# A change to a kernel

A Trainium2 kernel in raw Bass. Each change is traced through the code before it is run; then its result is given, and at the end why.

## The inputs

From the reference program:

~~~python
D_MODEL = 1024
BATCH = 1
SEQ = 512
DEPTH = 1
A_HEADS = 8
A_HEAD_DIM = 128
A_WIDTH = A_HEADS * A_HEAD_DIM
IDX_HEADS = 8
IDX_DIM = 64
TOPK_MAX = 256
Q_BLOCK = 64
B_HEADS = 8
B_KEY_DIM = 128
B_VAL_DIM = 128
B_QK_WIDTH = B_HEADS * B_KEY_DIM
B_V_WIDTH = B_HEADS * B_VAL_DIM
CONV_WIDTH = 4
CHUNK = 64
ROPE_THETA = 500000.0
ROPE_FRACTION = 4
EPS = 1e-6
SPLIT_SIZES = (A_WIDTH, A_WIDTH, A_WIDTH, A_WIDTH,
               IDX_HEADS * IDX_DIM, IDX_DIM, IDX_HEADS,
               B_QK_WIDTH, B_QK_WIDTH, B_V_WIDTH, B_V_WIDTH, B_HEADS, B_HEADS,
               D_MODEL, D_MODEL)
D_IN = 4 * A_WIDTH + IDX_HEADS * IDX_DIM + IDX_DIM + IDX_HEADS + 2 * B_QK_WIDTH + 2 * B_V_WIDTH + 2 * B_HEADS + 2 * D_MODEL
kernel_name = "hybrid_dsa_gdn_gated_merge_block"
_drawn_inputs = setup_inputs
def setup_inputs(seed: int = 0) -> dict:
    key = jax.random.key(seed)
    ks = jax.random.split(key, 20)
    nrm = jax.random.normal
    d = D_MODEL
    conv_ch = 2 * B_QK_WIDTH + B_V_WIDTH
    dt = jnp.exp(jax.random.uniform(ks[10], (DEPTH, B_HEADS), minval=np.log(1e-3), maxval=np.log(1e-1)))
    return {
        "x": nrm(ks[0], (BATCH, SEQ, d), jnp.float32),
        "c": nrm(ks[1], (BATCH, d), jnp.float32),
        "positions": (jnp.arange(SEQ, dtype=jnp.int32)[None, :]
                      + jax.random.randint(ks[2], (BATCH, 1), 0, 1024, dtype=jnp.int32)),
        "w_ada": nrm(ks[3], (DEPTH, d, 3 * d), jnp.float32) * (0.5 * d ** -0.5),
        "b_ada": nrm(ks[4], (DEPTH, 3 * d), jnp.float32) * 0.01,
        "pre_norm_gain": 1.0 + 0.05 * nrm(ks[5], (DEPTH, d), jnp.float32),
        "post_norm_gain": 1.0 + 0.05 * nrm(ks[6], (DEPTH, d), jnp.float32),
        "w_in": nrm(ks[7], (DEPTH, d, D_IN), jnp.float32) * d ** -0.5,
        "idx_k_ln_gain": 1.0 + 0.05 * nrm(ks[8], (DEPTH, IDX_DIM), jnp.float32),
        "idx_k_ln_bias": 0.02 * nrm(ks[9], (DEPTH, IDX_DIM), jnp.float32),
        "dn_conv_w": nrm(ks[11], (DEPTH, CONV_WIDTH, conv_ch), jnp.float32) * CONV_WIDTH ** -0.5,
        "dn_a_log": jnp.log(jax.random.uniform(ks[12], (DEPTH, B_HEADS), minval=1.0, maxval=16.0)),
        "dn_dt_bias": dt + jnp.log(-jnp.expm1(-dt)),
        "dn_norm_gain": 1.0 + 0.05 * nrm(ks[13], (DEPTH, B_VAL_DIM), jnp.float32),
        "w_a_out": nrm(ks[14], (DEPTH, A_WIDTH, d), jnp.float32) * A_WIDTH ** -0.5,
        "w_b_out": nrm(ks[15], (DEPTH, B_V_WIDTH, d), jnp.float32) * B_V_WIDTH ** -0.5,
        "w_o": nrm(ks[16], (DEPTH, d, d), jnp.float32) * d ** -0.5,
    }
def setup_inputs(seed=0):
    import zlib
    import numpy as np
    out = dict(_drawn_inputs(seed))
    spreads = {}
    factors = {'b_ada': 3.62, 'idx_k_ln_gain': 4.176, 'idx_k_ln_bias': 6.978, 'dn_norm_gain': 2.752}
    for name, (base, spread) in spreads.items():
        noise = np.random.default_rng([zlib.crc32(name.encode()), seed]).standard_normal(out[name].shape)
        drawn = base * np.exp(spread * noise) if base else spread * noise
        out[name] = __import__('jax').numpy.asarray(drawn.astype(out[name].dtype))
    for name, factor in factors.items():
        out[name] = (out[name] * factor).astype(out[name].dtype)
    return out
~~~

## The kernel

This version passes the check below. Parts that the changes do not touch are left out, as marked.

~~~python
from contextlib import ExitStack
import numpy as np
import concourse.bass as bass
from concourse import mybir
ALU = mybir.AluOpType
ACT = mybir.ActivationFunctionType
AX_X = mybir.AxisListType.X
F32 = mybir.dt.float32
F32R = mybir.dt.float32r
BF16 = mybir.dt.bfloat16
I32 = mybir.dt.int32
P = 128
D = 1024
S = 512
KT = D // P
NT = S // P
HEADS = 8
HD = 128
IDX_HEADS, IDX_DIM = 8, 64
TOPK = min(256, S // 4)
CONV = 4
# ... lines 22 to 40 left out
SUB = 16
R_CONV, R_GAIN, R_BADA, R_C = 0, CONV * 24, CONV * 24 + 8, CONV * 24 + 24
R2_LNG, R2_LNB, R2_NG = 0, 1, 2
RING = 4
# ... lines 45 to 73 left out
def constants():
# ... lines 75 to 86 left out
    cols = np.zeros((P, 4 + SUB * SUB), np.float32)
    for n, (rot, group) in enumerate(((HD // 4, P), (IDX_DIM // 4, IDX_DIM))):
        half = rot // 2
# ... lines 90 to 95 left out
class Steps:
    def __init__(self, sem, steps):
        self.sem, self.steps, self.made = sem, list(steps), 0
        assert len(set(self.steps)) == len(self.steps)
    def at(self, step, h=0):
        return self.sem, h * len(self.steps) + (self.steps.index(step) + 1)
    def inc(self, step):
        assert self.steps[self.made % len(self.steps)] == step, (step, self.steps[self.made % len(self.steps)])
        self.made += 1
        return self.sem, 1
# ... lines 106 to 110 left out
def program(nc, ctx, x, c, positions, w_ada, b_ada, pre_gain, post_gain, w_in, ln_gain, ln_bias, conv_w, a_log,
            dt_bias, norm_gain, w_a_out, w_b_out, w_o, cst_in, cols_in, out):
    cursor = [-(-nc.sbuf_base // 64) * 64]
    def place(name, shape, dt=F32, at=None):
        size = int(np.prod(shape[1:])) * (2 if dt == BF16 else 4)
        size = -(-size // 64) * 64
        if at is None:
            at = cursor[0]
            cursor[0] += size
        assert at + size <= nc.sbuf_usable_end, (name, at + size, nc.sbuf_usable_end)
        where[name] = at
        return nc.alloc_sbuf_tensor_at(name, list(shape), dt, offset=at)
# ... lines 123 to 125 left out
    cols = place("cols", [P, 4 + SUB * SUB])
    pcol = place("pcol", [P, 2, P])
    small_cols = place("small_cols", [P, 64])
# ... lines 129 to 132 left out
    eps_k = place("eps_k", [P, 4])
# ... lines 134 to 137 left out
    h_hi = place("h_hi", [P, KT, S], F32R)
    h_lo = place("h_lo", [P, KT, S], F32R)
# ... lines 140 to 142 left out
    base = cursor[0]
# ... lines 144 to 183 left out
    zero = place("zero", [P, 4 * NT * (P // SUB) * (SUB * P + SUB) // P], at=where["kd"])
# ... lines 185 to 201 left out
    th_b = place("th_b", [P, S], at=where["score"])
    ysum = [place("ysum0", [P, S], at=where["tab_sin"]), place("ysum1", [P, S], at=where["tab_cos"])]
    gate = place("gate", [P, D], at=where["binv"])
    ada = [place("ada0", [P, D], at=where["diag"]), place("ada1", [P, D], at=where["tz"] + ROW)]
    x_res = place("x_res", [P, NT, D], at=where["h_hi"])
    out_sb = place("out_sb", [P, NT, D], at=where["h_lo"])
# ... lines 208 to 214 stand in the diff
    pos_i = place("pos_i", [P, S], I32, at=where["w_hi"])
    pos_f = place("pos_f", [P, S], at=where["w_hi"] + S * 4)
    prow = place("prow", [P, P], at=where["w_hi"] + 2 * S * 4)
    prow2 = place("prow2", [3, P], at=where["w_hi"] + 2 * S * 4 + P * 4)
    gc_dram = nc.dram_tensor("gc_rows", (HEADS, S), F32).ap()
    STEP = SUB * P + SUB
# ... lines 221 to 223 left out
    ps = ctx.enter_context(nc.psum_tensor("ps", [P, 8, S], F32))
    def bank(b):
        return ps[:, b, :]
    def tiles(ap):
        return ap.rearrange("p (i f) -> p i f", i=NT)
    ident, triu, ones = cst[:, C_ID, :], cst[:, C_TRIU, :], cst[:, C_ONES, :]
    def over_tiles(block):
        return cst[:, block:block + 1, :].to_broadcast([P, NT, P])
    G, GC, GL, BETA, EGC, EKD, EGL, NBEGC, HBETA, TMP, NBETA = range(11)
    SS, RK, RK2, LCOL, VCOL, KCOL, SSQ, RQ = range(8)
    def gh(slot, h, n=P):
        v = gsc[:, slot, :, h:h + 1]
        return v.to_broadcast([P, NT, n]) if n > 1 else v
# ... lines 237 to 242 left out
    def per_tile(ap, n=P):
        return ap.unsqueeze(2).to_broadcast([P, NT, n])
    def pcol_at(n, h):
        return pcol[:, 0, n + h:n + h + 1]
    def blk(i):
        return slice(i * P, (i + 1) * P)
    def upper(i):
        return slice(i * P + 64, (i + 1) * P)
    def keys(qt):
        return slice(SO[qt], SO[qt] + (qt + 1) * P)
    def sem(name):
# ... lines 254 to 261 stand in the diff
    s_raw = [sem(f"weights_loaded{s}") for s in range(RING)]
    s_gct, s_zero = sem("decay_rows_stored"), sem("inverse_tiles_zeroed")
    s_low = [sem(f"key_decay_loaded{h}") for h in range(HEADS)]
    s_pb = sem("query_decay_loaded")
    s_lst = [sem(f"lower_stored{h}") for h in range(HEADS)]
    s_blk = [sem("lower_blocks_loaded0"), sem("lower_blocks_loaded1")]
    s_inv = [sem("inverse_stored0"), sem("inverse_stored1")]
# ... lines 269 to 284 stand in the diff
                                    "gc", "dkd", "nbeta", "hbeta", "nbegc", "kx", "ksh", "kss", "kcc", "kE", "kO"])
    small_pool = steps("small_pool", ["ms", "rstd"])
    iq_act = steps("iq_act", ["q"])
    iq_dve = steps("iq_dve", ["sh", "ss", "ad"])
    iq_pool = steps("iq_pool", ["cc"])
    LOGITS = [(hd, qt) for hd in range(IDX_HEADS) for qt in (1, 2, 3)]
    logit_pe = steps("logit_pe", [f"l{hd}_{qt}" for hd, qt in LOGITS])
    logit_act = steps("logit_act", [f"r{hd}_{qt}" for hd, qt in LOGITS])
    logit_dve = steps("logit_dve", [f"s{hd}_{qt}" for hd, qt in LOGITS]
# ... lines 294 to 314 left out
    solve_pe = steps("solve_pe", ["kT", "Z16", "dU16", "Z32", "T16", "dU32", "qk", "Z64", "ssq", "T32", "dU64", "vT"])
    solve_act = steps("solve_act", ["kd", "T16", "T32", "ssq", "vb"])
# ... lines 317 to 320 left out
    scan_pool = steps("scan_pool", ["r2", "ms", "ms2", "rs", "f"])
# ... lines 322 to 327 left out
    attend_act = steps("attend_act", ["Vt", "e0", "e1", "e2", "e3", "pc0", "pc1", "pc2", "pc3", "hi"])
    attend_dve = steps("attend_dve", ["m0", "m1", "m2", "m3", "nb", "rc", "p0", "p1", "p2", "p3", "oa", "lo"])
# ... lines 330 to 335 left out
    norm_pool = steps("norm_pool", [f"{a}{t}" for t in range(NT) for a in ("ms", "rs")])
# ... lines 337 to 351 left out
    def _(sp):
        sp.dma_start(prow[R_CONV:R_CONV + 96, :], conv_w.rearrange("w (m p) -> (w m) p", p=P)).then_inc(s_rows, 16)
        sp.dma_start(prow[R_GAIN:R_GAIN + 8, :], pre_gain.rearrange("(m p) -> m p", p=P)).then_inc(s_rows, 16)
        sp.dma_start(prow[R_BADA:R_BADA + 16, :], b_ada[0:2 * D].rearrange("(m p) -> m p", p=P)).then_inc(s_rows, 16)
        sp.dma_start(prow[R_C:R_C + 8, :], c.rearrange("a (m p) -> (a m) p", p=P)).then_inc(s_rows, 16)
        sp.dma_start(cst[:, 0:1, :], cst_in[:, 0:1, :]).then_inc(s_rows, 16)
# ... lines 358 to 371 stand in the diff
            sp.dma_start(x_sb[:, i, :], x[blk(i), :]).then_inc(s_x[i], 16)
        for k in range(4, KT - 1):
            conditioning(k)
        sp.dma_start(cst[:, 1:, :], cst_in[:, 1:, :]).then_inc(s_cst, 16)
        sp.dma_start(small_cols[:, 48:56], a_log.rearrange("(a n) -> a n", a=1).to_broadcast([P, 8])).then_inc(s_sc, 16)
        sp.dma_start(small_cols[:, 56:64], dt_bias.rearrange("(a n) -> a n", a=1).to_broadcast([P, 8])).then_inc(s_sc, 16)
# ... lines 378 to 385 left out
        def load(q):
# ... lines 387 to 393 left out
            if q >= RING:
                sp.wait_ge(lo_made, q - RING + 1)
            sp.dma_start(raw[:, q % RING, :, :], src).then_inc(s_raw[q % RING], 16)
        def clear():
            sp.wait_ge(*pro_pool.at("zero"))
            for n in range(2):
                sp.dma_start(inv_dram[n].rearrange("(p f) -> p f", p=P), zero[:]).then_inc(s_zero, 16)
        def key_decay(h):
            sp.dma_start(L[:, h].rearrange("p i f -> p (i f)"), gc_dram[h:h + 1, :].to_broadcast([P, S])).then_inc(s_low[h], 16)
        def query_decay(h):
            if h >= 1:
                sp.wait_ge(*q_pool.at("qe", h - 1))
            sp.dma_start(P_b[:], gc_dram[h:h + 1, :].to_broadcast([P, S])).then_inc(s_pb, 16)
# ... lines 407 to 436 left out
        def gate_weights(k):
            if k == 0:
                sp.wait_ge(*attend_pe.at("pv", HEADS - 1))
                sp.wait_ge(*attend_dve.at("lo", HEADS - 1))
            if k >= 2:
                sp.wait_ge(*gate_dve.at(f"g{k - 2}"))
            sp.dma_start(ada[k % 2][:], w_ada[k * P:(k + 1) * P, 2 * D:3 * D]).then_inc(s_gada[k % 2], 16)
        def gate_rows():
            sp.wait_ge(*gate_dve.at(f"g{KT - 1}"))
            sp.dma_start(ada[0][:], b_ada[2 * D:3 * D].rearrange("(a n) -> a n", a=1).to_broadcast([P, D])).then_inc(s_bc, 16)
            sp.dma_start(ada[1][:], post_gain.rearrange("(a n) -> a n", a=1).to_broadcast([P, D])).then_inc(s_bc, 16)
# ... lines 448 to 451 left out
        for r in range(-13, N_ROUNDS + 8):
# ... lines 453 to 479 left out
            if r == R_MIX[7] + 6:
                unit_ready(sp, "GB", KT - 1)
                sp.dma_start(x_res[:], x.rearrange("(i p) d -> p i d", p=P)).then_inc(s_xres, 16)
        for t in range(NT):
            sp.wait_ge(*norm_dve.at(f"x{t}"))
            sp.dma_start(out[t * P:(t + 1) * P, :], out_sb[:, t, :]).then_inc(s_out, 16)
        sp.wait_ge(s_out, 16 * NT)
    @block.tensor
    def _(pe):
        def project(q, rhs_hi, rhs_lo, ks, m=P):
            slot, out_ap = q % RING, ps[0:m, q % PROJ_BANKS, :]
# ... lines 491 to 499 left out
        def h_rhs(k):
            return h_hi[:, k, :]
        def hl_rhs(k):
            return h_lo[:, k, :]
        def part(r):
            q, quarter = r // 4 + 2, r % 4
            kind = UNITS[q][0]
            if quarter == 0 and q >= PROJ_BANKS:
                take_wait(pe, q - PROJ_BANKS)
            ks = range(2 * quarter, 2 * quarter + 2)
            if kind == "BO":
                if quarter == 0 and UNITS[q][1] == 0:
                    pe.wait_ge(*scan_dve.at("olo", HEADS - 1))
                project(q, lambda k: ob_hi[:, k, :], lambda k: ob_lo[:, k, :], ks)
            elif kind == "AO":
                if UNITS[q][1] == 0:
                    for k in ks:
                        pe.wait_ge(*attend_dve.at("lo", k))
# ... lines 518 to 523 stand in the diff
            for k in ks:
                pe.wait_ge(s_ada[k], 16)
                for n in range(4):
                    mm = pe.matmul(bank(2 + n), cb[:, k, :], w_ada_sb[:, k, n * S:(n + 1) * S], start=(k == 0),
                                   stop=(k == KT - 1))
            return mm
        pe.wait_ge(*pro_dve.at("cb"))
# ... lines 531 to 556 stand in the diff
                for i in range(NT):
                    mm = pe.transpose(ps[:, 6, i * P:i * P + N_SMALL], smT[0:N_SMALL, blk(i)], ident[0:N_SMALL, 0:N_SMALL])
                mm.then_inc(*small_pe.inc("smT"))
            elif r == 6:
                pe.wait_ge(*small_dve.at("g"))
                g_all = gsc[:, G, :, :].rearrange("p i h -> p (i h)")
                pe.matmul(ps[:, 6, 0:NT * HEADS], triu, g_all, start=True, stop=True).then_inc(*small_pe.inc("gc"))
                pe.matmul(ps[:, 6, NT * HEADS:2 * NT * HEADS], ones, g_all, start=True, stop=True).then_inc(
                    *small_pe.inc("gl"))
                for i in range(NT):
                    mm = pe.matmul(ps[0:HEADS, 7, blk(i)], gsc[:, G, i, :], triu, start=True, stop=True)
                mm.then_inc(*small_pe.inc("gcT"))
                pe.wait_ge(*small_dve.at("kd1"))
                for i in range(NT):
                    mm = pe.transpose(ps[:, 5, blk(i)], kdup[:, i, :], ident)
                mm.then_inc(*small_pe.inc("kT"))
        def logits(r):
            for m, (hd, qt) in enumerate(LOGITS):
# ... lines 575 to 581 left out
                if m >= 2:
                    pe.wait_ge(*logit_act.at("r{}_{}".format(*LOGITS[m - 2])))
                n = (qt + 1) * P
                pe.matmul(ps[:, 6 + m % 2, 0:n], iq[:, hd // 2, blk(qt)], kpad[:, hd % 2, 0:n], start=True,
                          stop=True).then_inc(*logit_pe.inc(f"l{hd}_{qt}"))
        def gram(h):
# ... lines 588 to 594 left out
            for i in range(NT):
                mm = pe.matmul(ps[:, 5, blk(i)], kraw[:, h, blk(i)], kraw[:, h, blk(i)], start=True, stop=True)
            mm.then_inc(*gram_pe.inc("gram"))
        def solve(h, rel):
# ... lines 599 to 641 left out
            elif rel == 9:
# ... lines 643 to 652 left out
                mm.then_inc(*solve_pe.inc("ssq"))
# ... lines 654 to 658 left out
            elif rel == 12:
# ... lines 660 to 665 left out
                pe.wait_ge(*solve_act.at("ssq", h))
# ... lines 667 to 669 left out
        def scan(h, rel):
# ... lines 671 to 679 left out
            elif rel in (18, 21, 24):
                i = (rel - 15) // 3
                pe.wait_ge(*scan_dve.at(f"st{i - 1}", h))
                pe.matmul(ps[:, 7, P:2 * P], kraw[:, h, blk(i)], state[:, (i - 1) % 2, :], start=True, stop=True).then_inc(
# ... lines 684 to 712 left out
        def attend(h, rel):
            qk = qk2[h % 2]
            if rel == 0:
# ... lines 716 to 720 left out
                for i in range(NT):
                    mm = pe.transpose(ps[:, 5, blk(i)], vT[:, blk(i)], ident)
                mm.then_inc(*attend_pe.inc("Vt"))
            elif rel in (1, 2):
# ... lines 725 to 734 left out
                for qt in (0, 1) if rel == 1 else (2, 3):
                    n = (qt + 1) * P
                    pe.matmul(ps[:, SB[qt], 0:n], qk[:, 0, blk(qt)], qk[:, 1, 0:n], start=True, stop=True).then_inc(
                        *attend_pe.inc(f"s{qt}"))
            elif rel in (5, 6):
                for kt in (0, 1) if rel == 5 else (2, 3):
                    for qt in range(kt, NT):
                        if kt == 0:
                            pe.wait_ge(*attend_dve.at(f"p{qt}", h))
                        mm = pe.transpose(ps[:, SB[kt], blk(qt)], prob[:, SO[qt] + kt * P:SO[qt] + (kt + 1) * P], ident)
# ... lines 745 to 750 left out
                                   stop=(kt == NT - 1), skip_group_check=True)
                mm.then_inc(*attend_pe.inc("pv"))
        def gate_sum():
            pe.wait_ge(*gate_dve.at(f"g{KT - 1}"))
            pe.wait_ge(*attend_act.at("pc3", HEADS - 1))
            for n in range(2):
# ... lines 757 to 762 stand in the diff
                solve(h, r - R_DELTA[h])
            for h in range(HEADS):
                attend(h, r - R_ATT[h])
            for h in range(HEADS):
                if r == R_GRAM[h]:
                    gram(h)
            small(r)
# ... lines 770 to 776 stand in the diff
            pair = slice(1, 3) if g % 2 == 0 else slice(0, 4, 3)
            pe.wait_ge(hi_made, Q_OUT + 2 * g + 2)
            pe.wait_ge(lo_made, Q_OUT + 2 * g + 2)
            if g == 0:
                order = ([(t, k) for t in (1, 2, 3) for k in range(KT - 1)] + [(t, KT - 1) for t in (1, 2, 3)]
                         + [(0, k) for k in range(KT)])
# ... lines 783 to 786 left out
            for t, k in order:
# ... lines 788 to 791 left out
                pe.matmul(o_ap, y_hi[k][:, blk(t)], w_hi[:, pair, k, :], start=(k == 0), stop=False)
                pe.matmul(o_ap, y_hi[k][:, blk(t)], w_lo[:, pair, k, :], start=False, stop=False)
                mm = pe.matmul(o_ap, y_lo[k][:, blk(t)], w_hi[:, pair, k, :], start=False, stop=(k == KT - 1))
# ... lines 795 to 797 left out
                mm.then_inc(unit_done, 2)
    @block.scalar
    def _(act):
        def split(q, n=P):
            slot = q % RING
            act.wait_ge(s_raw[slot], (q // RING + 1) * 16 + (16 if slot == 0 else 0))
            if q == 0:
                act.wait_ge(*pro_act.at("cos"))
                act.wait_ge(*pro_act.at("sinI"))
            if q >= RING:
                act.wait_ge(unit_done, q - RING + 1)
            act.activation(w_hi[:, slot, :, 0:n], raw[:, slot, :, 0:n], ACT.Copy).then_inc(hi_made, 1)
        for i in range(NT):
            act.wait_ge(s_x[i], 16)
            if i > 0:
# ... lines 813 to 831 stand in the diff
        def small(r):
            if r == 0:
                unit_ready(act, "S", 0)
                act.activation(smT[0:N_SMALL, :], ps[0:N_SMALL, 0, :], ACT.Copy).then_inc(*small_act.inc("smT"))
            elif r == 1:
                act.wait_ge(*small_dve.at("sm"))
                act.activation(gsc[:, TMP, :, :], sm[:, :, SM_BETA:SM_BETA + HEADS], ACT.Tanh, scale=0.5).then_inc(
                    *small_act.inc("tanh"))
                act.wait_ge(*small_dve.at("az"))
                act.activation(gsc[:, EGC, :, :], gsc[:, EKD, :, :], ACT.Exp, scale=-1.0).then_inc(*small_act.inc("ab"))
                act.wait_ge(s_sc, 32)
                act.activation(small_cols[:, 48:56], small_cols[:, 48:56], ACT.Exp).then_inc(*small_act.inc("na"))
# ... lines 844 to 846 left out
            elif r == 6:
                act.wait_ge(*small_pe.at("gcT"))
                act.activation(gcT[:], ps[0:HEADS, 7, :], ACT.Copy).then_inc(*small_act.inc("gcT"))
# ... lines 850 to 853 left out
        def index_rows(r):
            for n in range(4):
                if r == ends_at("I", n):
                    unit_ready(act, "I", n)
                    act.wait_ge(s_zero, 2 * 16)
                    act.activation(iq[:, n, :], bank(unit_bank("I", n)), ACT.Copy).then_inc(*iq_act.inc("q"))
            for m, (hd, qt) in enumerate(LOGITS):
                if r != ends_at("I", hd // 2) + 4 + m % 6 // 2:
                    continue
                act.wait_ge(*logit_pe.at(f"l{hd}_{qt}"))
                if m >= 2:
                    act.wait_ge(*logit_dve.at("s{}_{}".format(*LOGITS[m - 2])))
                n = (qt + 1) * P
                act.activation(relu[:, m % 2, 0:n], ps[:, 6 + m % 2, 0:n], ACT.Relu, scale=IDX_DIM ** -0.5).then_inc(
                    *logit_act.inc(f"r{hd}_{qt}"))
        def merge_gate(n):
            unit_ready(act, "GA", n)
            act.activation(th[:, n, :], bank(unit_bank("GA", n)), ACT.Tanh, scale=0.5).then_inc(*ga_act.inc("t"))
        def key(h, rel):
            if rel == 0:
                unit_ready(act, "K", h)
                act.activation(kraw[:, h, :], bank(unit_bank("K", h)), ACT.Copy, scale=pcol_at(R_CONV + 3 * 24 + 8, h)).then_inc(
                    *key_act.inc("tap"))
            elif rel == 2:
# ... lines 878 to 882 left out
                act.activation(tz[:, 1, :], kraw[:, h, :], ACT.Tanh, scale=0.5).then_inc(*key_act.inc("tanh"))
# ... lines 884 to 893 left out
        def rows(h, rel):
            if rel == 4:
# ... lines 896 to 901 left out
                act.activation(yq[:], bank(unit_bank("Q", h)), ACT.Copy, scale=pcol_at(R_CONV + 3 * 24, h)).then_inc(
                    *q_act.inc("tap"))
            elif rel == 6:
# ... lines 905 to 907 left out
                act.activation(tz[:, 0, :], yq[:], ACT.Tanh, scale=0.5).then_inc(*q_act.inc("tanh"))
            elif rel == 8:
# ... lines 910 to 912 left out
                act.activation(yv[:], bank(unit_bank("V", h)), ACT.Copy, scale=pcol_at(R_CONV + 3 * 24 + 16, h)).then_inc(
                    *v_act.inc("tap"))
            elif rel == 10:
                act.wait_ge(*v_dve.at("3", h))
                act.wait_ge(*q_dve.at("s", h))
                act.activation(tz[:, 0, :], yv[:], ACT.Tanh, scale=0.5).then_inc(*v_act.inc("tanh"))
            elif rel == 12:
# ... lines 920 to 923 left out
                act.activation(tz[:, 1, :], bank(unit_bank("Z", h)), ACT.Tanh, scale=0.5).then_inc(*z_act.inc("tanh"))
        def solve(h, rel):
# ... lines 926 to 932 left out
            elif rel == 5:
                act.wait_ge(*solve_pe.at("T16", h))
                act.activation(T[:], tiles(bank(4)), ACT.Copy).then_inc(*solve_act.inc("T16"))
            elif rel == 10:
                act.wait_ge(*solve_pe.at("T32", h))
                act.activation(T[:], tiles(bank(4)), ACT.Copy).then_inc(*solve_act.inc("T32"))
                act.wait_ge(*solve_pe.at("ssq", h))
                act.activation(kst[:, SSQ, h, :], ps[:, 5, 0:NT], ACT.Copy).then_inc(*solve_act.inc("ssq"))
# ... lines 941 to 948 left out
        def scan(h, rel):
            if rel in (17, 20, 23, 26):
                i = (rel - 17) // 3
                act.wait_ge(*scan_pe.at(f"O{i}", h))
                act.activation(o_tok[:, i, :], ps[:, 6, P:2 * P], ACT.Copy).then_inc(*scan_act.inc(f"o{i}"))
# ... lines 954 to 965 left out
            elif rel == 30:
                act.wait_ge(*scan_dve.at("og", h))
                act.activation(ob_hi[:, h, :], obt[:], ACT.Copy).then_inc(*scan_act.inc("ohi"))
        def attention_rows(h, r):
            if r == ends_at("AQ", h):
# ... lines 971 to 978 left out
                act.activation(qk2[h % 2][:, 0, :], bank(unit_bank("AQ", h)), ACT.Copy).then_inc(*aq_act.inc("c"))
            if r == ends_at("AK", h):
                unit_ready(act, "AK", h)
                act.activation(qk2[h % 2][:, 1, :], bank(unit_bank("AK", h)), ACT.Copy).then_inc(*ak_act.inc("c"))
            if r == ends_at("AV", h):
# ... lines 984 to 988 left out
                act.activation(vT[:], bank(unit_bank("AV", h)), ACT.Copy).then_inc(*av_act.inc("c"))
            if r == ends_at("AZ", h):
# ... lines 991 to 995 left out
                act.activation(za[:], bank(unit_bank("AZ", h)), ACT.Tanh, scale=0.5).then_inc(*az_act.inc("c"))
        SB = (3, 4, 6, 7)
        def attend(h, rel):
            if rel == 0:
# ... lines 1000 to 1002 left out
                act.activation(Vt[:].rearrange("p i f -> p (i f)"), bank(5), ACT.Copy).then_inc(*attend_act.inc("Vt"))
            elif rel == 3:
                act.wait_ge(*attend_dve.at("nb", h))
                for qt in range(NT):
                    act.activation(prob[:, keys(qt)], prob[:, keys(qt)], ACT.Exp, bias=amx[:, 1, qt:qt + 1],
                                   scale=HD ** -0.5, accum_out=amx[:, 2, qt:qt + 1]).then_inc(*attend_act.inc(f"e{qt}"))
            elif rel in (6, 7):
                for kt in (0, 1) if rel == 6 else (2, 3):
# ... lines 1011 to 1013 left out
                    act.activation(probT[:, PO[kt]:PO[kt] + S - kt * P], ps[:, SB[kt], kt * P:S], ACT.Copy).then_inc(
                        *attend_act.inc(f"pc{kt}"))
            elif rel == 9:
# ... lines 1017 to 1019 left out
                act.activation(oa_hi[h][:], oat[:], ACT.Copy).then_inc(*attend_act.inc("hi"))
        def mix(m, r):
            if r == ends_at("GB", m):
# ... lines 1023 to 1027 left out
                act.activation(th_b[:], bank(unit_bank("GB", m)), ACT.Tanh, scale=0.5).then_inc(*mix_act.inc("tb"))
            if r == ends_at("AO", m):
# ... lines 1030 to 1032 left out
                act.activation(y_hi[m][:], ysum[0][:], ACT.Copy, scale=0.5).then_inc(*mix_act.inc("yhi"))
        def inverse(b, rel):
            if rel == -4:
                if b == 1:
                    act.wait_ge(s_inv[0], 2 * 16)
                act.activation(binv[:, 1], cols[:, 4:].rearrange("p (i j) -> p i j", i=SUB), ACT.Copy).then_inc(
                    *inv_act.inc("T"))
            elif rel == SUB // 2:
                act.wait_ge(*inv_dve.at(f"r{SUB - 1}", b))
                act.activation(binv[:, 2], binv[:, 1].rearrange("p i j -> p j i"), ACT.Copy).then_inc(*inv_act.inc("U"))
        for r in range(N_ROUNDS):
# ... lines 1044 to 1066 left out
            if r % 4 == 1 and RING <= r // 4 + 4 < len(UNITS):
                split(r // 4 + 4)
        mix(KT - 1, N_ROUNDS)
        for q in range(Q_OUT + 2, Q_OUT + 8):
            split(q)
        for t in range(NT):
            act.wait_ge(*norm_pe.at(f"t{t}"))
            act.activation(oscr[:, t, :], ps[:, 2 * t:2 * t + 2, :], ACT.Square,
                           accum_out=small_cols[:, t:t + 1]).then_inc(*norm_act.inc(f"sq{t}"))
    @block.gpsimd
    def _(pool):
        def split(q, n=P):
            slot = q % RING
            pool.wait_ge(hi_made, q + 1)
            if q >= RING:
                pool.wait_ge(unit_done, q - RING + 1)
            pool.tensor_tensor(w_lo[:, slot, :, 0:n], raw[:, slot, :, 0:n], w_hi[:, slot, :, 0:n].bitcast(F32),
                               ALU.subtract).then_inc(lo_made, 1)
        pool.memset(nhalf[:], -0.5).then_inc(*pro_pool.inc("half"))
        pool.memset(eps_k[:], 4.0 * EPS).then_inc(*pro_pool.inc("eps_k"))
        pool.wait_ge(*pro_pool.at("eps_k"))
        for i in range(NT):
            pool.wait_ge(*pro_act.at(f"ssq{i}"))
        pool.tensor_scalar(small_cols[:, 4:8], small_cols[:, 0:4], 1.0 / D, EPS, ALU.mult, ALU.add).then_inc(
            *pro_pool.inc("ms"))
        pool.wait_ge(*pro_pool.at("ms"))
        pool.tensor_tensor(small_cols[:, 4:8], small_cols[:, 4:8], nhalf[:, 0:4], ALU.pow).then_inc(*pro_pool.inc("rstd"))
        pool.wait_ge(*pro_act.at("cos"))
# ... lines 1095 to 1109 stand in the diff
        pool.wait_ge(*pro_pool.at("kpadE"))
        pool.memset(kpad[0:64, 1, :], 0.0).then_inc(*pro_pool.inc("kpadO"))
        pool.wait_ge(*pro_pool.at("kpadO"))
        pool.memset(zero[:], 0.0).then_inc(*pro_pool.inc("zero"))
        def small(r):
            if r == 1:
                pool.wait_ge(*small_dve.at("var"))
                pool.tensor_scalar(small_cols[:, 40:44], small_cols[:, 36:40], 1.0 / IDX_DIM, EPS, ALU.mult, ALU.add).then_inc(
                    *small_pool.inc("ms"))
                pool.wait_ge(*small_pool.at("ms"))
                pool.tensor_tensor(small_cols[:, 40:44], small_cols[:, 40:44], nhalf[:, 0:4], ALU.pow).then_inc(
                    *small_pool.inc("rstd"))
# ... lines 1122 to 1128 left out
        def up_decay(h):
# ... lines 1130 to 1132 left out
            pool.tensor_tensor(Dup[:], tiles(P_b[:]), gh(GC, h, P), ALU.subtract).then_inc(*up_pool.inc("y"))
# ... lines 1134 to 1141 left out
        def query(h, rel):
            if rel == 8:
                pool.wait_ge(*q_dve.at("s", h))
                if h >= 1:
                    pool.wait_ge(*solve_pe.at("ssq", h - 1))
# ... lines 1147 to 1151 left out
            elif rel == 11:
                pool.wait_ge(*solve_act.at("ssq", h))
                pool.tensor_tensor(kst[:, RQ, h, :], kst[:, SSQ, h, :], eps_k[:], ALU.add).then_inc(*q_pool.inc("eps"))
                pool.wait_ge(*q_pool.at("eps", h))
                pool.tensor_tensor(kst[:, RQ, h, :], kst[:, RQ, h, :], nhalf[:, 0:NT], ALU.pow).then_inc(*q_pool.inc("rq"))
        def scan(h):
# ... lines 1158 to 1162 left out
            pool.tensor_tensor(f, f, fo[:, h, 0, :], ALU.mult).then_inc(*scan_pool.inc("ms"))
            pool.wait_ge(*scan_pool.at("ms", h))
# ... lines 1165 to 1169 left out
        def rope(h):
            pool.wait_ge(*rope_dve.at("sh", h))
            pool.tensor_tensor(qk2[h % 2][0:32, :, :], qk2[h % 2][0:32, :, :],
                               tab_cos[0:32, 0:1, :].to_broadcast([32, 2, S]), ALU.mult).then_inc(*rope_pool.inc("cc"))
        for r in range(N_ROUNDS):
# ... lines 1175 to 1190 left out
            if r % 4 == 1 and RING <= r // 4 + 4 < len(UNITS):
                split(r // 4 + 4)
        for q in range(Q_OUT + 2, Q_OUT + 8):
            split(q)
        for t in range(NT):
            pool.wait_ge(*norm_act.at(f"sq{t}"))
            pool.tensor_scalar(small_cols[:, 8 + t:9 + t], small_cols[:, t:t + 1], 1.0 / D, EPS, ALU.mult,
                               ALU.add).then_inc(*norm_pool.inc(f"ms{t}"))
            pool.wait_ge(*norm_pool.at(f"ms{t}"))
            pool.tensor_tensor(small_cols[:, 8 + t:9 + t], small_cols[:, 8 + t:9 + t], nhalf[:, 0:1], ALU.pow).then_inc(
                *norm_pool.inc(f"rs{t}"))
    @block.vector
    def _(dve):
        dve.wait_ge(*pro_pe.at("rowsT"))
        dve.tensor_copy(pcol[:, 0, :], ps[:, 7, 0:P]).then_inc(*pro_dve.inc("pcol"))
        dve.wait_ge(*pro_dve.at("pcol"))
        dve.tensor_copy(cb[:], pcol[:, 0, R_C:R_C + KT].unsqueeze(2).to_broadcast([P, KT, P])).then_inc(*pro_dve.inc("cb"))
# ... lines 1208 to 1214 stand in the diff
                *pro_dve.inc(name))
        dve.wait_ge(*pro_dve.at("angI"))
        magic = 1.5 * 2.0 ** 23
        dve.tensor_scalar(turns, ang, 1.0 / (2 * np.pi), magic, ALU.mult, ALU.add).then_inc(*pro_dve.inc("turns"))
        dve.wait_ge(*pro_dve.at("turns"))
        dve.tensor_scalar(turns, turns, magic, None, ALU.subtract).then_inc(*pro_dve.inc("whole"))
# ... lines 1221 to 1240 left out
        dve.wait_ge(*pro_pe.at("rows2T"))
        dve.tensor_copy(pcol[:, 1, 0:3], ps[:, 7, P:P + 3]).then_inc(*pro_dve.inc("pcol2"))
        dve.wait_ge(*pro_dve.at("pcol2"))
        dve.tensor_scalar(small_cols[:, 44:45], pcol[:, 1, R2_NG:R2_NG + 1], 0.5, None, ALU.mult).then_inc(
            *pro_dve.inc("hgain"))
        dve.wait_ge(*pro_pool.at("rstd"))
# ... lines 1247 to 1280 stand in the diff
                dve.wait_ge(*small_pe.at("smT"))
                dve.tensor_copy(sm[:], tiles(bank(6))[:, :, 0:N_SMALL]).then_inc(*small_dve.inc("sm"))
                dve.wait_ge(*small_dve.at("sm"))
                dve.tensor_reduce(small_cols[:, 32:36], sm[:, :, 0:IDX_DIM], AX_X, ALU.add).then_inc(*small_dve.inc("mu"))
                dve.wait_ge(*small_dve.at("mu"))
                dve.tensor_scalar(small_cols[:, 32:36], small_cols[:, 32:36], 1.0 / IDX_DIM, None, ALU.mult).then_inc(
                    *small_dve.inc("mus"))
                dve.wait_ge(*small_dve.at("mus"))
                dve.tensor_tensor(cent[:], sm[:, :, 0:IDX_DIM], per_tile(small_cols[:, 32:36], IDX_DIM),
                                  ALU.subtract).then_inc(*small_dve.inc("cent"))
# ... lines 1291 to 1293 left out
                dve.tensor_reduce(small_cols[:, 36:40], csq[:], AX_X, ALU.add).then_inc(*small_dve.inc("var"))
                dve.tensor_scalar(sm[:, :, SM_IW:SM_IW + IDX_HEADS], sm[:, :, SM_IW:SM_IW + IDX_HEADS], IDX_HEADS ** -0.5,
                                  None, ALU.mult).then_inc(*small_dve.inc("iw"))
                dve.wait_ge(s_sc, 32)
                dve.tensor_tensor(gsc[:, G, :, :], sm[:, :, SM_DECAY:SM_DECAY + HEADS],
                                  small_cols[:, 56:64].unsqueeze(1).to_broadcast([P, NT, HEADS]), ALU.add).then_inc(
# ... lines 1300 to 1303 left out
            elif r == 2:
                dve.wait_ge(*small_pool.at("rstd"))
                for n in range(2):
                    dve.tensor_tensor(kdup[:, :, n * IDX_DIM:(n + 1) * IDX_DIM], cent[:],
                                      per_tile(small_cols[:, 40:44], IDX_DIM), ALU.mult).then_inc(*small_dve.inc(f"kd{n}"))
# ... lines 1309 to 1313 left out
            elif r == 3:
# ... lines 1315 to 1319 left out
                dve.scalar_tensor_tensor(out=gsc[:, G, :, :], in0=gsc[:, G, :, :], scalar=-1.0,
                                         in1=small_cols[:, 48:56].unsqueeze(1).to_broadcast([P, NT, HEADS]), op0=ALU.mult,
                                         op1=ALU.mult).then_inc(*small_dve.inc("g"))
            elif r == 6:
# ... lines 1324 to 1327 left out
                dve.tensor_tensor(gsc[:, TMP, :, :], gsc[:, GL, :, :], gsc[:, GC, :, :], ALU.subtract).then_inc(
# ... lines 1329 to 1337 left out
            elif r == 9:
# ... lines 1339 to 1347 left out
                dve.wait_ge(*pro_pool.at("kpadO"))
                dve.tensor_tensor(kpad[0:64, 0, :], kx[0:64, :], ksw[0:64, :], ALU.add).then_inc(*small_dve.inc("kE"))
                dve.tensor_tensor(kpad[64:P, 1, :], kx[64:P, :], ksw[64:P, :], ALU.add).then_inc(*small_dve.inc("kO"))
        def index_rows(r):
# ... lines 1352 to 1361 left out
            for m, (hd, qt) in enumerate(LOGITS):
# ... lines 1363 to 1366 left out
                dve.wait_ge(*logit_act.at(f"r{hd}_{qt}"))
                if hd == 0:
                    ins = dve.tensor_scalar(score[:, keys(qt)], relu[:, m % 2, 0:n], w, None, ALU.mult)
                else:
                    dve.wait_ge(*logit_dve.at(f"s{hd - 1}_{qt}"))
                    ins = dve.scalar_tensor_tensor(out=score[:, keys(qt)], in0=relu[:, m % 2, 0:n], scalar=w,
                                                   in1=score[:, keys(qt)], op0=ALU.mult, op1=ALU.add)
                ins.then_inc(*logit_dve.inc(f"s{hd}_{qt}"))
# ... lines 1375 to 1451 left out
        def solve(h, rel):
            par = h % 2
            if rel in (1, 5):
                s, mask = ((16, C_M16), (32, C_M32))[rel // 5]
                dve.wait_ge(*solve_pe.at(f"Z{s}", h))
                dve.tensor_tensor(Zs[:], tiles(bank(3)), over_tiles(mask), ALU.mult).then_inc(*solve_dve.inc(f"Z{s}"))
            elif rel in (3, 7):
# ... lines 1459 to 1462 left out
                dve.tensor_tensor(U[:, par], U[:, par], tiles(bank(3)), ALU.add).then_inc(*solve_dve.inc(f"U{s}"))
# ... lines 1464 to 1575 left out
        def gate_rows(r):
# ... lines 1577 to 1587 left out
            if r == R_MIX[1] + 6 * KT + 10:
                dve.wait_ge(*gate_pe.at("gate"))
                dve.wait_ge(s_bc, 32)
                for n in range(2):
                    half = slice(n * S, (n + 1) * S)
# ... lines 1593 to 1647 left out
        add(name, a if name in ("c", "positions") else a[0])
# ... lines 1649 to 1654 left out
~~~

## The check

Each version is built for the chip and then run in the instruction-level simulator with its race detector on. The run must end, and the outputs must be finite and agree with the reference within bounds. A version can fail by a data race, a semaphore race, a deadlock, NaN or inf, wrong values, a read of memory that it has not written, or a refusal by the build. The simulator fills memory that was never written with NaN and refuses most reads of bytes that still belong to an earlier tile. The race detector takes semaphore waits and drains, with what follows from them, as order. Queue order serves between TensorE's matmuls and transposes, except in the row-tile case below; on another engine it does not order a compute instruction's write after an earlier compute instruction's read, whatever the distance. It also counts as data races, when nothing orders them, two engines on one PSUM bank and 32-partition quadrant, reads included; two matmuls from different row tiles of one tiling mode into one bank and quadrant; and two Pool instructions in which different Q7 cores both read or both write the same 16 partitions, the cores being counted from each operand's start partition. A wait on an engine's compute instruction covers its earlier compute instructions. Most reads of SBUF or PSUM bytes last written under another tensor's name are refused, padding included.

## Change 1, to the kernel above

~~~diff
--- before.py
+++ after.py
@@ -208,7 +208,7 @@
     oscr = place("oscr", [P, NT, 2, S], at=where["kraw"])
     w_ada_sb = place("w_ada_sb", [P, KT, 2 * D], at=base)
     x_sb = place("x_sb", [P, NT, D], at=base + KT * 2 * D * 4)
-    scratch16 = place("scratch16", [P, 16, P], at=base + KT * 2 * D * 4)
+    scratch16 = place("scratch16", [P, 16, P], at=base)
     xT = place("xT", [P, KT, S], at=base + KT * 2 * D * 4 + NT * D * 4)
     cb = place("cb", [P, KT, P], at=base + KT * 2 * D * 4 + NT * D * 4 + KT * S * 4)
     rp = place("rp", [P, 4, 2 * S], at=where["w_lo"])
@@ -254,8 +254,8 @@
         return ctx.enter_context(nc.semaphore(name))
     def steps(name, names):
         return Steps(sem(name), names)
-    s_rows, s_rows2, s_cst, s_pos, s_sc, s_bc, s_xres, s_out = (sem(n) for n in (
-        "rows_loaded", "rows2_loaded", "constants_loaded", "positions_loaded", "scalars_loaded", "gate_rows_loaded",
+    s_rows, s_rows2, s_cst, s_cols, s_pos, s_sc, s_bc, s_xres, s_out = (sem(n) for n in (
+        "rows_loaded", "rows2_loaded", "constants_loaded", "columns_loaded", "positions_loaded", "scalars_loaded", "gate_rows_loaded",
         "residual_loaded", "output_stored"))
     s_x = [sem(f"x_loaded{i}") for i in range(NT)]
     s_ada = [sem(f"w_ada_loaded{k}") for k in range(KT)]
@@ -269,16 +269,15 @@
     s_T, s_U = sem("T_loaded"), [sem("U_loaded0"), sem("U_loaded1")]
     s_gada = [sem("gate_weights_loaded0"), sem("gate_weights_loaded1")]
     hi_made, lo_made, unit_done = sem("hi_made"), sem("lo_made"), sem("unit_done")
-    pro_pe = steps("pro_pe", ["rowsT", "rows2T"] + [f"x{k}" for k in range(KT)] + ["mod"])
-    pro_act = steps("pro_act", [f"ssq{i}" for i in range(NT)] + ["sinA", "sinI", "cos"] + [f"x{k}" for k in range(1, KT, 2)]
-                    + [f"hi{k}" for k in range(KT)])
+    pro_pe = steps("pro_pe", ["rowsT", "rows2T", "mod"] + [f"x{k}" for k in range(KT)])
+    pro_act = steps("pro_act", [f"ssq{i}" for i in range(NT)] + ["sinA", "sinI", "cos"]
+                    + [f"{a}{k}" for n in range(0, KT, 2) for a, k in (("hi", n), ("h", n + 1), ("hi", n + 1))])
     pro_dve = steps("pro_dve", ["pcol", "cb", "posf", "angA", "angI", "turns", "whole", "r1", "r2", "r3", "rc",
                                 "wrap", "rc2", "clamp", "clampc", "pcol2", "hgain"]
-                    + [f"xn{i}" for i in range(NT)] + [f"x{k}" for k in range(0, KT, 2)]
-                    + [f"{a}{k}" for n in range(0, KT, 2) for a, k in (
-                        ("shift", n), ("scale", n), ("mb", n), ("scg", n), ("h", n), ("shift", n + 1), ("scale", n + 1),
-                        ("mb", n + 1), ("scg", n + 1), ("h", n + 1), ("lo", n))])
-    pro_pool = steps("pro_pool", ["half", "eps_k", "ms", "rstd", "lo1", "lo3", "lo5", "lo7", "kpadE", "kpadO", "zero"])
+                    + [f"xn{i}" for i in range(NT)] + [f"{a}{k}" for k in range(4) for a in ("shift", "scale")] + ["mb0", "scg0"]
+                    + ["h0", "lo0", "shift4", "scale4", "lo1", "shift5", "scale5", "h2", "lo2", "shift6", "scale6", "lo3",
+                       "shift7", "scale7", "mb1", "scg1", "h4", "lo4", "lo5", "h6", "lo6", "lo7"])
+    pro_pool = steps("pro_pool", ["half", "eps_k", "ms", "rstd", "kpadE", "kpadO", "zero"])
     small_pe = steps("small_pe", ["smT", "gc", "gl", "gcT", "kT"])
     small_act = steps("small_act", ["smT", "tanh", "ab", "na", "ln", "gcT", "egc", "egl", "ekd"])
     small_dve = steps("small_dve", ["sm", "mu", "mus", "cent", "csq", "var", "iw", "z", "az", "kd0", "kd1", "beta", "sp1", "sp", "g",
@@ -358,14 +357,14 @@
         def conditioning(k):
             sp.dma_start(w_ada_sb[:, k, :], w_ada[k * P:(k + 1) * P, 0:2 * D]).then_inc(s_ada[k], 16)
         conditioning(0)
+        sp.dma_start(pos_i[:], positions.to_broadcast([P, S])).then_inc(s_pos, 16)
+        sp.dma_start(cols[:], cols_in).then_inc(s_cols, 16)
         conditioning(1)
         for r, v in ((R2_LNG, ln_gain), (R2_LNB, ln_bias)):
             for n in range(2):
                 sp.dma_start(prow2[r:r + 1, n * IDX_DIM:(n + 1) * IDX_DIM],
                              v.rearrange("(a n) -> a n", a=1)).then_inc(s_rows2, 16)
         sp.dma_start(prow2[R2_NG:R2_NG + 1, :], norm_gain.rearrange("(a n) -> a n", a=1)).then_inc(s_rows2, 16)
-        sp.dma_start(pos_i[:], positions.to_broadcast([P, S])).then_inc(s_pos, 16)
-        sp.dma_start(cols[:], cols_in).then_inc(s_cst, 16)
         conditioning(2)
         conditioning(3)
         for i in range(NT):
@@ -518,6 +517,7 @@
                 project(q, lambda k: oa_hi[k][:], lambda k: oa_lo[k][:], ks)
             else:
                 project(q, h_rhs, hl_rhs, ks)
+        X_BANK = [6, 7, 2, 4]
         pe.wait_ge(s_rows, 16 * 5)
         pe.transpose(ps[:, 7, 0:P], prow[:], ident).then_inc(*pro_pe.inc("rowsT"))
         def condition(ks):
@@ -531,26 +531,32 @@
         condition(range(2))
         pe.wait_ge(s_rows2, 16 * 5)
         pe.transpose(ps[:, 7, P:P + 3], prow2[:], ident[0:3, 0:3]).then_inc(*pro_pe.inc("rows2T"))
-        condition(range(2, 6))
-        XB = [0, 1, 6, 7]
-        for k in range(KT):
+        condition(range(2, KT)).then_inc(*pro_pe.inc("mod"))
+        def turn(k):
             if k == 0:
                 pe.wait_ge(*pro_dve.at(f"xn{NT - 1}"))
                 pe.wait_ge(*pro_dve.at("pcol2"))
-            if k >= 4:
-                pe.wait_ge(*(pro_dve if k % 2 == 0 else pro_act).at(f"x{k - 4}"))
+            elif k in (2, 3):
+                pe.wait_ge(*pro_dve.at("scale3"))
+            elif k >= 4:
+                pe.wait_ge(*(pro_act if k % 2 else pro_dve).at(f"h{k - 4}"))
             for i in range(NT):
-                mm = pe.transpose(ps[:, XB[k % 4], blk(i)], x_sb[:, i, blk(k)], ident)
+                mm = pe.transpose(ps[:, X_BANK[k % 4], blk(i)], x_sb[:, i, blk(k)], ident)
             mm.then_inc(*pro_pe.inc(f"x{k}"))
-        condition(range(6, KT)).then_inc(*pro_pe.inc("mod"))
-        pe.wait_ge(*pro_dve.at("x6"))
-        for _ in range(3):
-            pe.matmul(bank(6), cb[:, KT - 1, :], w_ada_sb[:, KT - 1, 0:S], start=True, stop=True)
+        turn(0)
+        turn(1)
+        pe.wait_ge(s_cst, 16)
+        for _ in range(2):
+            pe.matmul(bank(0), cb[:, KT - 1, :], w_ada_sb[:, KT - 1, 0:S], start=True, stop=True)
+        turn(2)
+        turn(3)
         for k in range(KT):
             pe.wait_ge(*pro_act.at(f"hi{k}"))
-            pe.wait_ge(*(pro_pool if k % 2 else pro_dve).at(f"lo{k}"))
+            pe.wait_ge(*pro_dve.at(f"lo{k}"))
             project(0, h_rhs, hl_rhs, [k], N_SMALL)
             project(1, h_rhs, hl_rhs, [k])
+            if k + 4 < KT:
+                turn(k + 4)
         def small(r):
             if r == 0:
                 pe.wait_ge(*small_act.at("smT"))
@@ -757,6 +763,7 @@
                 mm = pe.matmul(bank(3 + n), ones, gate[:, n * S:(n + 1) * S], start=True, stop=True)
             mm.then_inc(*gate_pe.inc("gate"))
         for r in range(N_ROUNDS):
+            part(r)
             for h in range(HEADS):
                 scan(h, r - R_DELTA[h])
             for h in range(HEADS):
@@ -770,7 +777,6 @@
             logits(r)
             if r == R_MIX[1] + 6 * KT + 2:
                 gate_sum()
-            part(r)
         pe.wait_ge(*mix_act.at("yhi", KT - 2))
         pe.wait_ge(*mix_dve.at("ylo", KT - 2))
         for g in range(4):
@@ -813,19 +819,23 @@
                 act.wait_ge(*pro_act.at(f"ssq{i - 1}"))
             act.activation(xT[:, 0:2, :], x_sb[:, i, :].rearrange("p (a b) -> p a b", a=2), ACT.Square,
                            accum_out=small_cols[:, i:i + 1]).then_inc(*pro_act.inc(f"ssq{i}"))
-        act.wait_ge(s_cst, 32)
+        act.wait_ge(s_cols, 16)
         act.wait_ge(*pro_dve.at("clampc"))
         for t, name in ((0, "sinA"), (1, "sinI")):
             act.activation(tab_sin[:, t, :], rp[:, 2, t * S:(t + 1) * S], ACT.Sin, scale=cols[:, 2 + t:3 + t]).then_inc(
                 *pro_act.inc(name))
         act.activation(tab_cos[:].rearrange("p a b -> p (a b)"), rp[:, 3, :], ACT.Sin).then_inc(*pro_act.inc("cos"))
-        for k in range(1, KT, 2):
-            act.wait_ge(*pro_pe.at(f"x{k}"))
-            act.activation(xT[:, k, :], ps[:, [0, 1, 6, 7][k % 4], :], ACT.Copy).then_inc(*pro_act.inc(f"x{k}"))
         split(0, N_SMALL)
         split(1)
         for k in range(KT):
-            act.wait_ge(*pro_dve.at(f"h{k}"))
+            if k % 2 == 0:
+                act.wait_ge(*pro_dve.at(f"h{k}"))
+            else:
+                act.wait_ge(*pro_pe.at(f"x{k}"))
+                act.wait_ge(*pro_dve.at(f"scg{k // 4}"))
+                act.activation(xT[:, k, :], ps[:, [6, 7, 2, 4][k % 4], :], ACT.Identity, bias=small_cols[:, 8 + k:9 + k],
+                               scale=small_cols[:, 24 + k:25 + k]).then_inc(*pro_act.inc(f"h{k}"))
+                act.wait_ge(*pro_act.at(f"h{k}"))
             act.activation(h_hi[:, k, :], xT[:, k, :], ACT.Copy).then_inc(*pro_act.inc(f"hi{k}"))
             if k % 4 == 3:
                 split(2 + k // 4)
@@ -1095,15 +1105,11 @@
         pool.wait_ge(*pro_act.at("sinI"))
         split(0, N_SMALL)
         split(1)
-        for k in range(1, KT, 2):
-            pool.wait_ge(*pro_act.at(f"hi{k}"))
-            pool.tensor_tensor(h_lo[:, k, :], xT[:, k, :], h_hi[:, k, :].bitcast(F32), ALU.subtract).then_inc(
-                *pro_pool.inc(f"lo{k}"))
-            if k % 4 == 3:
-                split(2 + k // 4)
+        pool.wait_ge(s_cst, 16)
+        pool.wait_ge(*pro_dve.at("lo7"))
+        for q in range(2, RING):
+            split(q)
         pool.wait_ge(*pro_pe.at("mod"))
-        pool.wait_ge(*pro_pool.at("lo7"))
-        pool.wait_ge(*pro_dve.at("lo6"))
         pool.wait_ge(*pro_act.at("hi7"))
         pool.wait_ge(lo_made, RING)
         pool.memset(kpad[64:P, 0, :], 0.0).then_inc(*pro_pool.inc("kpadE"))
@@ -1208,7 +1214,7 @@
         dve.wait_ge(s_pos, 16)
         dve.tensor_copy(pos_f[:], pos_i[:]).then_inc(*pro_dve.inc("posf"))
         dve.wait_ge(*pro_dve.at("posf"))
-        dve.wait_ge(s_cst, 32)
+        dve.wait_ge(s_cols, 16)
         ang, turns, r, rc = (rp[:, n, :] for n in range(4))
         for t, name in ((0, "angA"), (1, "angI")):
             dve.tensor_scalar(rp[:, 0, t * S:(t + 1) * S], pos_f[:], cols[:, t:t + 1], None, ALU.mult).then_inc(
@@ -1247,34 +1253,40 @@
         for i in range(NT):
             dve.tensor_scalar(x_sb[:, i, :], x_sb[:, i, :], small_cols[:, 4 + i:5 + i], None, ALU.mult).then_inc(
                 *pro_dve.inc(f"xn{i}"))
-        for k in range(0, KT, 2):
-            dve.wait_ge(*pro_pe.at(f"x{k}"))
-            if k == 0:
-                dve.wait_ge(*pro_act.at("ssq3"))
-            dve.tensor_copy(xT[:, k, :], ps[:, [0, 1, 6, 7][k % 4], :]).then_inc(*pro_dve.inc(f"x{k}"))
         dve.wait_ge(*pro_pe.at("mod"))
+        dve.wait_ge(*pro_act.at("ssq3"))
+        dve.wait_ge(s_cst, 16)
         mod = small_cols[:, 8:24].rearrange("p (a k) -> p a k", a=2)
         mod_bias = pcol[:, 0, R_BADA:R_BADA + 16].rearrange("p (a k) -> p a k", a=2)
-        for k in range(KT):
+        def extract(k):
             for a, name in enumerate(("shift", "scale")):
                 b = 8 * a + k
                 dve.tensor_tensor_reduce(scratch16[:, b, :], ps[:, 2 + b // 4, blk(b % 4)], ident, 1.0, 0.0, ALU.mult, ALU.add,
                                          small_cols[:, 8 + b:9 + b]).then_inc(*pro_dve.inc(f"{name}{k}"))
-            dve.wait_ge(*pro_dve.at(f"scale{k}"))
-            dve.tensor_tensor(mod[:, :, k:k + 1], mod[:, :, k:k + 1], mod_bias[:, :, k:k + 1], ALU.add).then_inc(
-                *pro_dve.inc(f"mb{k}"))
-            dve.wait_ge(*pro_dve.at(f"mb{k}"))
-            dve.scalar_tensor_tensor(out=small_cols[:, 24 + k:25 + k], in0=small_cols[:, 16 + k:17 + k], scalar=1.0,
-                                     in1=pcol[:, 0, R_GAIN + k:R_GAIN + k + 1], op0=ALU.add, op1=ALU.mult).then_inc(
-                *pro_dve.inc(f"scg{k}"))
-            dve.wait_ge(*pro_dve.at(f"scg{k}"))
-            dve.wait_ge(*(pro_dve if k % 2 == 0 else pro_act).at(f"x{k}"))
-            dve.tensor_scalar(xT[:, k, :], xT[:, k, :], small_cols[:, 24 + k:25 + k], small_cols[:, 8 + k:9 + k],
-                              ALU.mult, ALU.add).then_inc(*pro_dve.inc(f"h{k}"))
-            if k % 2 == 1:
-                dve.wait_ge(*pro_act.at(f"hi{k - 1}"))
-                dve.tensor_tensor(h_lo[:, k - 1, :], xT[:, k - 1, :], h_hi[:, k - 1, :].bitcast(F32),
-                                  ALU.subtract).then_inc(*pro_dve.inc(f"lo{k - 1}"))
+        def scales(n):
+            part = slice(4 * n, 4 * n + 4)
+            dve.wait_ge(*pro_dve.at(f"scale{4 * n + 3}"))
+            dve.tensor_tensor(mod[:, :, part], mod[:, :, part], mod_bias[:, :, part], ALU.add).then_inc(*pro_dve.inc(f"mb{n}"))
+            dve.wait_ge(*pro_dve.at(f"mb{n}"))
+            dve.scalar_tensor_tensor(out=small_cols[:, 24 + 4 * n:28 + 4 * n], in0=mod[:, 1, part], scalar=1.0,
+                                     in1=pcol[:, 0, R_GAIN + 4 * n:R_GAIN + 4 * n + 4], op0=ALU.add, op1=ALU.mult).then_inc(
+                *pro_dve.inc(f"scg{n}"))
+            dve.wait_ge(*pro_dve.at(f"scg{n}"))
+        for k in range(4):
+            extract(k)
+        scales(0)
+        for k in range(KT):
+            if k == 4:
+                scales(1)
+            if k % 2 == 0:
+                dve.wait_ge(*pro_pe.at(f"x{k}"))
+                dve.tensor_scalar(xT[:, k, :], ps[:, [6, 7, 2, 4][k % 4], :], small_cols[:, 24 + k:25 + k],
+                                  small_cols[:, 8 + k:9 + k], ALU.mult, ALU.add).then_inc(*pro_dve.inc(f"h{k}"))
+            dve.wait_ge(*pro_act.at(f"hi{k}"))
+            dve.tensor_tensor(h_lo[:, k, :], xT[:, k, :], h_hi[:, k, :].bitcast(F32), ALU.subtract).then_inc(
+                *pro_dve.inc(f"lo{k}"))
+            if k < 4:
+                extract(4 + k)
         swap_idx = [(i + 8) % 16 if i < 16 else i for i in range(32)]
         def small(r):
             if r == 1:
~~~

### Trace

1. Hunks in order.
 - `scratch16` moves from the address of `x_sb` to `base`, the address of `w_ada_sb`.
 - A semaphore `s_cols` splits the `cols` load from `s_cst`.
 - The lists `pro_pe`, `pro_act`, `pro_dve`, `pro_pool` are reordered.
 - SP issues `pos_i` and `cols` earlier.
 - PE: `X_BANK = [6, 7, 2, 4]`. All conditioning runs before the transposes, `turn(k)` is interleaved with projections, and two dummy matmuls go to bank 0.
 - PE: `part(r)` moves to the front of each round.
 - ACT: the wait is on `s_cols`, the `x1,x3,x5,x7` copies go, and odd `h{k}` are made by ACT from PSUM.
 - Pool: odd `lo` work goes; splits 2 and 3 follow `lo7`.
 - DVE: `s_cols`, then `extract`/`scales`, even `h`, all `lo`.

2. Do the step lists match the code? PE makes rowsT, rows2T, mod, x0..x7, as listed. ACT makes hi0, h1, hi1, hi2, h3, hi3 and so on to hi7, as listed. DVE at k=0 makes h0, lo0, shift4, scale4. k=1 makes lo1, shift5, scale5; k=2 makes h2, lo2, shift6, scale6; k=3 makes lo3, shift7, scale7. k=4 makes mb1, scg1, h4, lo4; then lo5, h6, lo6, lo7. The assert in `inc` holds throughout.

3. `scratch16` is 16*128*4 = 8192 bytes, exactly `w_ada_sb[:, 0, :]` (2*1024*4). DVE writes it after `pro_pe.at("mod")`, which covers every conditioning read. The dummy matmuls read `w_ada_sb[:, 7, 0:S]`, another 8 KiB row. Nothing reads row 0 later. Pool's `kpad` and `zero` memsets wait for `lo7`, after all extracts, and lie above `scratch16`. Closed.

4. PSUM in the prologue. `extract(k)` for k=0..3 reads banks 2 and 4 (b=k, b=8+k); for k=4..7 it reads banks 3 and 5. `turn(2)` and `turn(3)` overwrite banks 2 and 4 after `scale3`. `turn(4)` (bank 6) waits for DVE h0, `turn(5)` (bank 7) for ACT h1, `turn(6)` (bank 2) for h2, `turn(7)` (bank 4) for h3. The old bank 7 contents (rows, rows2) were read before `pcol2`, which `turn(0)` waits for. No two engines meet in a bank.

5. The dummy matmuls write bank 0 with start and stop; `project(0, ..., [0], ...)` comes later on the same engine and its reader takes only the projection. Their read of `w_ada_sb` row 7 precedes x7 on PE; x7 leads to ACT h7, hi7. Likely closed.

6. Does the handshake cycle? PE k=0 needs hi0 and lo0. hi0 needs h0, h0 needs x0 and scg0, both made before this loop. `turn(4)` follows project k=0 and is needed only by h4. ACT h5 needs x5, issued after project k=1, and lo1 needs only hi1. k=7 needs x7, issued after project k=3. `split(2)` and `split(3)` on ACT need only raw data. No cycle.

7. Operands: ACT Identity from PSUM to SBUF with [P,1] bias and scale is legal; DVE `tensor_scalar` has one PSUM input; `tensor_tensor_reduce` has one PSUM input plus `ident`. `small_cols` 8..23 are mod values and 24..31 are gains, in time through scg0 and scg1. xT[:,1] was ACT's square scratch, and h1 waits for scg0, after `ssq3`.

8. Removed block on ACT: the loop `for k in range(1, KT, 2)` held `act.wait_ge(*pro_pe.at(f"x{k}"))`, and it stood before `split(0, N_SMALL)` and `split(1)`. What did those waits order? `split` writes `w_hi[:, slot, :, 0:n]`. The uses `w_hi[:, pair, k, :]` give a slot of KT*P*4 = 4096 bytes. Aliases: `pos_i` at 0..2047, `pos_f` at 2048..4095, `prow` at 4096..4607, `prow2` at 4608..5119. So slot 1 (4096..8191) covers `prow` and `prow2`, and split(1) writes it over all columns.

9. Is `pos_i`/`pos_f` finished before split(0)? ACT waits for `clampc`; DVE's posf, angA and angI precede it. `prow` is read by PE at rowsT; DVE waits for rowsT before pcol, which precedes clampc. Both close.

10. Is `prow2` finished before split(1)? Its reader is `pe.transpose(ps[:, 7, P:P + 3], prow2[:], ident[0:3, 0:3])`, rows2T, value 2 of pro_pe; its writers are five DMAs on `s_rows2`. In the old order x1 on PE is after rows2T, so the removed wait covered it. In the new order ACT has, before split(1): `s_x[i]`, its own ssq, `s_cols`, `clampc`, its own cos and sinI, and `s_raw[slot]`.

11. Does `clampc` cover rows2T? The list reads `"clamp", "clampc", "pcol2", "hgain"`, and `dve.wait_ge(*pro_pe.at("rows2T"))` stands just before pcol2, after clampc. DVE's earlier printed PE wait is only rowsT. rows2T comes after rowsT on PE, with `condition(range(2))` between, so rowsT covers nothing of it. ACT's first new PE-dependent wait is `pro_dve.at("h0")`, after both splits.

12. Could a DMA semaphore carry it? `s_x`, `s_cols` and `s_raw[1]` count loads issued from SP. The Trainium skill's DMA page says completion is not FIFO per issuing engine, and an issue after the `s_rows2` loads does not show that PE read them. The printed SP lines hold no wait on PE before these loads. Lines 378 to 385, 387 to 393 and 1221 to 1240 are left out and could hold one, but nothing printed shows it.

13. So ACT's write of w_hi slot 1, bytes 4608..5119, is unordered against PE's read of `prow2` on partitions 0..2. In time the transpose probably runs first, so values would be right, but the detector takes only waits and drains as order. This is a race between engines.

14. Pool's `w_lo` splits overwrite `rp`, each of whose four planes is 4096 bytes. Pool waits for cos and sinI, which follow clampc. Closed.

15. `s_cst` now reaches 16. PE, Pool and DVE wait for 16, and `cols` readers wait on `s_cols`.

16. `part(r)` first: q = r//4 + 2 at r=0 writes bank 2, last read by h6, covered by lo6. Its split is at round 4q-15 against use at 4q-8, so no cycle there. The AO and BO waits depend on left-out round tables and are not settled.

17. Ranking: the `prow2` race follows from removed waits and holds on every schedule unless an unprinted wait covers it. A deadlock from the moved `part(r)` is only possible. The forecast is a data race.

Verdict before the run: it fails with a data race (chance of passing: 20 in 100).

### Result

The version failed with a data race.

~~~text
RaceCondition: Single-core race (core 0)
WRITE(w_hi_65) without proper synchronization with prior op READ(prow2_168) which is PE instruction #10, but this WRITE is only synchronized with PE instructions through #1.
Prior Instruction I-569 :  PE Matmult wait:S[rows2_loaded]>=80 out=[dt.float32@ps_set+3712:[[4096, 128], [1, 3]]] in=[dt.float32@cst_49_set:[[1152, 3], [1, 3]], dt.float32@prow2_168_set:[[128, 3], [1, 128]]] start_tensor_calc=True stop_tensor_calc=True is_transpose=True tile_size=(32, 128) tile_position=(0, 0)  update:S[pro_pe]++1
Current Instruction I-5082 : ACT Activation wait:S[weights_loaded1]>=16 out=[dt.float32r@w_hi_65_set+1024:[[4096, 128], [1, 1024]]] in=[dt.float32@raw_64_set+1024:[[4096, 128], [1, 1024]], 0, 1, 0] func=ActivationFunctionType.Copy  update:S[hi_made]++1
~~~

## Trying a fix

Steps 8 to 13 found it: prior op I-569, PE #10 on prow2_168, is rows2T (rowsT is #1, eight conditioning matmuls follow); current I-5082 on w_hi_65, waiting only for weights_loaded1, is ACT's split(1). A direct rows2T wait, which also follows rows2_loaded, closes it.

~~~diff
--- before.py
+++ after.py
@@ -826,4 +826,5 @@
                 *pro_act.inc(name))
         act.activation(tab_cos[:].rearrange("p a b -> p (a b)"), rp[:, 3, :], ACT.Sin).then_inc(*pro_act.inc("cos"))
+        act.wait_ge(*pro_pe.at("rows2T"))
         split(0, N_SMALL)
         split(1)
~~~

ACT now waits for pro_pe to reach 2 before both splits, so the write to slot 1 follows the transpose and the five loads it waited for. PE reaches rows2T without needing any ACT split, so no cycle appears, and no step or byte is added. The remaining risk is a fault hidden behind this one, chiefly the moved part(r) with its left-out round tables. Chance of passing: 82 in 100.

The patched version passed the check.

The pass confirms that ordering both splits after `rows2T` removes the last fault the check sees; the patched version was not run on a chip. The patch cures the race. It also holds back `split(0)`, which writes only slot 0 and does not touch `prow2`. A wait between `split(0, N_SMALL)` and `split(1)` on ACT would leave `split(0)` free of that order, a placement no run has tested.

## Why change 1 failed

The rule that decides the case comes from the check: a write by one engine after another's read of the same bytes needs a semaphore wait or a drain, or what follows from them. The Trainium skill's overview says that engines run independently and that unsynchronized access is a real hazard, so a chip could lose the layer-norm and norm-gain rows if ACT ran ahead.

The trace in hindsight. Steps 8 to 11 decided it, and they hold. Step 12 left open that unprinted SP or DVE lines might carry the order; the failing run settles that they held none that covered this read. Step 16's "writes bank 2" leans on `PROJ_BANKS`, whose definition is not printed. Step 13's "probably runs first" is a guess about timing: the message names the read as the prior operation, which does not show the order on a chip.

The possible deadlock from the moved `part(r)` in step 17 is settled too: the patched version keeps that move, and its run ended and passed.

To carry over. When a change deletes waits from an engine, check each later access by that engine that they ordered: which remaining wait or drain, direct or through other engines, still orders it after the earlier uses of the same bytes, here the read of `prow2` under `w_hi` slot 1.
